# A change to a kernel

A Trainium2 kernel in raw Bass. Each change is traced through the code before it is run; then its result is given, and at the end why.

## The inputs

From the reference program:

~~~python
D_MODEL = 1024
BATCH = 1
SEQ = 512
DEPTH = 2
CHUNK = 64
Q_BLOCK = 128
DSA_Q_BLOCK = 64
ROPE_THETA = 10000.0
HEAD_DIM = 64
LN_EPS = 1e-5
DIFF_HEADS = 4
DIFF_V_DIM = 2 * HEAD_DIM
DSA_HEADS = 8
IDX_HEADS = 4
DSA_TOPK_MAX = 256
IDX_W_SCALE = (IDX_HEADS * HEAD_DIM) ** -0.5
FOX_HEADS = 8
N_BRANCH = 3
BRANCH_WIDTH = 512
N_EXPERTS = 32
N_GROUPS = 4
EXPERTS_PER_GROUP = N_EXPERTS // N_GROUPS
TOP_K = 2
D_EXPERT = 512
MOE_BLOCK = 128
DEEPNORM_ALPHA = (2 * DEPTH) ** 0.25
DEEPNORM_BETA = (8 * DEPTH) ** -0.25
DIFF_QK_WIDTH = DIFF_HEADS * 2 * HEAD_DIM
DIFF_V_WIDTH = DIFF_HEADS * DIFF_V_DIM
DSA_WIDTH = DSA_HEADS * HEAD_DIM
IDX_Q_WIDTH = IDX_HEADS * HEAD_DIM
FOX_WIDTH = FOX_HEADS * HEAD_DIM
IN_SPLITS = (DIFF_QK_WIDTH, DIFF_QK_WIDTH, DIFF_V_WIDTH,
             DSA_WIDTH, DSA_WIDTH, DSA_WIDTH,
             IDX_Q_WIDTH, HEAD_DIM, IDX_HEADS,
             FOX_WIDTH, FOX_WIDTH, FOX_WIDTH, FOX_HEADS,
             N_BRANCH * D_MODEL)
def setup_inputs(seed: int = 0) -> dict:
    key = jax.random.key(seed)
    ks = jax.random.split(key, 20)
    def nrm(k, shape, scale):
        return jax.random.normal(k, shape, jnp.float32) * scale
    x = nrm(ks[0], (BATCH, SEQ, D_MODEL), 1.0)
    offset = jax.random.randint(ks[1], (BATCH, 1), 0, SEQ, dtype=jnp.int32)
    positions = offset + jnp.arange(SEQ, dtype=jnp.int32)[None, :]
    return {
        'x': x,
        'positions': positions,
        'ln_in_g': 1.0 + nrm(ks[2], (D_MODEL,), 0.02),
        'ln_in_b': nrm(ks[3], (D_MODEL,), 0.02),
        'w_in': nrm(ks[4], (DEPTH, D_MODEL, IN_WIDTH), D_MODEL ** -0.5),
        'b_forget': 3.0 + nrm(ks[5], (DEPTH, FOX_HEADS), 0.5),
        'diff_lam': nrm(ks[6], (DEPTH, 4, HEAD_DIM), 0.1),
        'diff_norm_g': 1.0 + nrm(ks[7], (DEPTH, DIFF_V_DIM), 0.02),
        'w_br': nrm(ks[8], (DEPTH, N_BRANCH, BRANCH_WIDTH, D_MODEL),
                    BRANCH_WIDTH ** -0.5 * DEEPNORM_BETA),
        'w_o': nrm(ks[9], (DEPTH, D_MODEL, D_MODEL), D_MODEL ** -0.5 * DEEPNORM_BETA),
        'ln1_g': 1.0 + nrm(ks[10], (DEPTH, D_MODEL), 0.02),
        'ln1_b': nrm(ks[11], (DEPTH, D_MODEL), 0.02),
        'w_router': nrm(ks[12], (D_MODEL, N_EXPERTS), D_MODEL ** -0.5),
        'b_router': nrm(ks[13], (N_EXPERTS,), 0.01),
        'w_gate': nrm(ks[14], (DEPTH, N_EXPERTS, D_MODEL, D_EXPERT), D_MODEL ** -0.5),
        'w_up': nrm(ks[15], (DEPTH, N_EXPERTS, D_MODEL, D_EXPERT), D_MODEL ** -0.5),
        'w_down': nrm(ks[16], (DEPTH, N_EXPERTS, D_EXPERT, D_MODEL),
                      D_EXPERT ** -0.5 * DEEPNORM_BETA),
        'ln2_g': 1.0 + nrm(ks[17], (DEPTH, D_MODEL), 0.02),
        'ln2_b': nrm(ks[18], (DEPTH, D_MODEL), 0.02),
    }
def setup_inputs(seed=0):
    import zlib
    import numpy as np
    out = dict(_drawn_inputs(seed))
    spreads = {}
    factors = {'diff_norm_g': 3.552}
    for name, (base, spread) in spreads.items():
        noise = np.random.default_rng([zlib.crc32(name.encode()), seed]).standard_normal(out[name].shape)
        drawn = base * np.exp(spread * noise) if base else spread * noise
        out[name] = __import__('jax').numpy.asarray(drawn.astype(out[name].dtype))
    for name, factor in factors.items():
        out[name] = (out[name] * factor).astype(out[name].dtype)
    return out
~~~

## The kernel

This version passes the check below. Parts that the changes do not touch are left out, as marked.

~~~python
import math
from contextlib import ExitStack
import numpy as np
import concourse.bass as bass
from concourse import mybir
ALU = mybir.AluOpType
ACT = mybir.ActivationFunctionType
AX = mybir.AxisListType
F32 = mybir.dt.float32
BF16 = mybir.dt.bfloat16
I32 = mybir.dt.int32
F32R = mybir.dt.float32r
U32 = mybir.dt.uint32
P = 128
T = 512
NT = T // P
D = 1024
KD = D // P
DEPTH = 2
assert DEPTH == 2
HD = 64
# ... lines 22 to 24 left out
SCALE = HD ** -0.5
# ... lines 26 to 33 left out
BW = 512
KB = BW // P
IDX_H = 4
W_IN = 8012
COL = dict(dq=0, dk=512, dv=1024, sq=1536, sk=2048, sv=2560, iq=3072, ik=3328, iw=3392,
           fq=3396, fk=3908, fv=4420, ff=4932, g=4940)
# ... lines 40 to 49 left out
NTURN = NEXP // EPT
# ... lines 51 to 61 left out
    def __init__(self, book, name, sem, turns=NTURN):
        self.book, self.sem, self.turns = book, sem, turns
# ... lines 64 to 66 left out
        book.live[name] = self.n
    def tick(self, key=None, by=1):
        s = self.book.scope
        self.n[s] += by
        if key is not None:
            self.marks[key] = (s, self.n[s])
        return by
# ... lines 74 to 87 left out
    def at(self, key, l=0, i=NTURN - 1):
        s, n = self.marks.get(key, ("pre", 0))
        return self.value(s, n, l, i)
# ... lines 91 to 96 left out
        self.totals, self.marks, self.live, self.where, self.scope = {}, {}, {}, {}, "pre"
# ... lines 98 to 105 left out
        self.read = read
def trunk(nc, book, ins, out):
# ... lines 108 to 113 left out
    with ExitStack() as ctx:
        def sb(name, shape, dt=F32):
            return ctx.enter_context(nc.sbuf_tensor(name, shape, dt))
        def signal(name, turns=NTURN):
            return Signal(book, name, ctx.enter_context(nc.semaphore(name)), turns)
        ps = ctx.enter_context(nc.psum_tensor("ps", [P, 8, 512], F32))
        bank = [Bank(book, b, ps[:, b, :], ctx.enter_context(nc.semaphore(f"bank{b}_full")),
                     ctx.enter_context(nc.semaphore(f"bank{b}_read"))) for b in range(8)]
# ... lines 122 to 128 left out
        ring = sb("ring", [P, RING, PIECE])
# ... lines 130 to 144 left out
        br = sb("br", [P, NEXP])
        b_f = sb("b_f", [P, 1])
# ... lines 147 to 149 left out
        iw = sb("iw", [P, NT, IDX_H])
# ... lines 151 to 155 left out
        qT = scr[:, 0:2048].rearrange("p (b t) -> p b t", t=T)
# ... lines 157 to 169 left out
        wr = scr[:, 14336:14336 + KD * NEXP]
        relu = [scr[:, 14336:14848], scr[:, 14848:15360]]
        ffx, ffe = scr[0:8, 15360:15872], scr[0:8, 15872:16384]
        lamv = scr[:, 7680:7936].rearrange("p (a d) -> p a d", d=HD)
# ... lines 174 to 185 left out
        xT = [scr[:, 10240 + n * KD * C:10240 + (n + 1) * KD * C].rearrange("p (k c) -> p k c", c=C) for n in range(2)]
# ... lines 187 to 191 left out
        iwT = scr[0:IDX_H, 5120:5632]
# ... lines 193 to 237 left out
        small_land = signal("small_land")
# ... lines 239 to 241 left out
        hi_ready = signal("hi_ready")
        lo_ready = signal("lo_ready")
        unit_used = signal("unit_used")
        hT_hi_ready = signal("hT_hi_ready")
        wr_hi_ready = signal("wr_hi_ready")
        wr_ready = signal("wr_ready")
        dve_seq = signal("dve_seq")
        act_seq = signal("act_seq")
# ... lines 250 to 255 stand in the diff
        roped = signal("roped")
        turn_land = [signal(f"turn_land{n}") for n in range(2)]
        ffe_ready = signal("ffe_ready")
        ffl_ready = signal("ffl_ready")
        lam_prod = signal("lam_prod")
# ... lines 261 to 296 left out
        pieces = ["idx"]
        for b in BRANCHES:
            pieces += [b + "q", b + "k", b + "v", b + "g0", b + "g1", b + "br"]
        pieces += ["wo0", "wo1"]
        in_slot = {name: n % MRING for n, name in enumerate(pieces)}
        slots = [ring[:, s, :] for s in range(RING)]
# ... lines 303 to 316 stand in the diff
        def unit_part(part, name, q):
            k, c = raw_unit(name, q).shape[1:]
# ... lines 319 to 325 stand in the diff
                return ("g", name[0], 4 * int(name[2]) + q)
            return (name, q)
        def wait_unit_used(eng, name, q, l):
            key = unit_end(name, q)
            if key is None:
                eng.wait_ge(unit_used.sem, unit_used.at((name, q), l))
            else:
                b = book.where.get(key, 0)
                eng.wait_ge(bank[b].full.sem, bank[b].full.at(key, l))
        last_reader = {"wo0": ("m", NT - 1, 1), "wo1": ("m", NT - 1, 1)}
        for b in BRANCHES:
            last_reader[b + "br"] = ("br", b, KD - 1)
# ... lines 338 to 354 left out
        with nc.Block() as block:
            def over_load(sp, one, j, b):
# ... lines 357 to 359 left out
                for s, w in enumerate((w_gate, w_up, w_down)):
                    src = w[one, bass.ds(e, 1)].rearrange("o q p c -> p (o q c)")
# ... lines 362 to 382 left out
                book.scope = "tail"
                eng.reg_add(blocks_before[eng.engine], blocks_before[eng.engine], n_over)
            @block.sync
            def _(sp):
                book.scope = "pre"
# ... lines 388 to 395 stand in the diff
                    pos_land.sem, pos_land.tick("all", 16))
                sp.dma_start(cf[:, :], c_f32).then_inc(pos_land.sem, pos_land.tick("all", 16))
                sp.dma_start(h[:, :, :], x[0].rearrange("(t p) d -> p t d", p=P)).then_inc(
                    x_land.sem, x_land.tick("all", 16))
                for src, dst in ((c_bf16, cb[:, :]),
# ... lines 401 to 404 left out
                    sp.dma_start(dst, src).then_inc(const_land.sem, const_land.tick("all", 16))
                index_weights(slice(0, 1), "idx pre")
                count_blocks(sp)
                with sp.Fori(0, DEPTH) as l:
                    book.scope = "layer"
                    one = bass.ds(l, 1)
                    def multiplied(key, i=NTURN - 1):
                        b = book.where.get(key, 0)
                        sp.wait_ge(bank[b].full.sem, bank[b].full.at(key, l, i))
                        alone(sp)
                    def released(name):
# ... lines 416 to 422 stand in the diff
                            continue
                        s = in_slot[name]
                        if n == MRING:
                            sp.wait_ge(h_ready.sem, h_ready.start(l))
                            alone(sp)
                            for src, dst in (
                                    (b_forget[one, :].rearrange("o c -> c o"), b_f[FFT:FFT + 8, :]),
                                    (diff_lam[one].rearrange("o a d -> (o a d)").partition_broadcast(P),
                                     lamv[:, :, :].rearrange("p a d -> p (a d)")),
                                    (c_lam[one, :].rearrange("o c -> (o c)").partition_broadcast(P), laminit[:, :]),
                                    (diff_norm_g[one, :].rearrange("o c -> (o c)").partition_broadcast(P), norm_g[:, :])):
                                sp.dma_start(dst, src).then_inc(small_land.sem, small_land.tick("all", 16))
                        if n >= MRING:
                            released(pieces[n - MRING])
                        if name[1:] == "br":
                            parts = [(w_br[one, WBR[name[0]]].rearrange("o (k p) c -> p (o k) c", p=P), cols(s, KB))]
                        elif name[:2] == "wo":
                            r0 = int(name[2]) * BW
                            parts = [(w_o[one, r0:r0 + BW, :].rearrange("o (k p) c -> p (o k) c", p=P), cols(s, KB))]
                        else:
                            c = COL[name] if name in COL else COL["g"] + WBR[name[0]] * D + int(name[2]) * BW
                            parts = [(w_in[one, :, c:c + BW].rearrange("o (k p) c -> p (o k) c", p=P), cols(s))]
                        for src, dst in parts:
                            sp.dma_start(dst, src).then_inc(land[s].sem, land[s].tick(name, 16))
                    def expert_piece(n, key, e):
                        s, m = piece_slot(n), piece_of(n)[1]
                        src = (w_gate, w_up, w_down)[m][one, e].rearrange("o q p c -> p (o q c)")
# ... lines 450 to 453 left out
                    for n in range(XRING):
                        if n == 0:
                            multiplied(("o", "s", NSTEP - 1))
                        elif n == 1:
                            multiplied(("g", "s", KD - 1))
                        elif piece_slot(n) < MRING:
                            released([p_ for p_ in pieces if in_slot[p_] == piece_slot(n)][-1])
# ... lines 461 to 480 left out
                    overflow(sp, l, lambda j, b: over_load(sp, one, j, b))
# ... lines 482 to 489 left out
                    with sp.If(l < DEPTH - 1):
                        index_weights(slice(DEPTH - 1, DEPTH), "idx next")
# ... lines 492 to 501 left out
            def _(pe):
                mm = nc.tensor.matmul
                turn = {"pj": 0}
                def free(b, l=0, i=0):
                    pe.wait_ge(bank[b].read, bank[b].full.now(l, i))
                def filled(ins, b, key):
                    book.where[key] = b
                    ins.then_inc(bank[b].full.sem, bank[b].full.tick(key))
                def in_sbuf(b, key, l=0, i=NTURN - 1):
                    pe.wait_ge(bank[b].read, bank[b].full.at(key, l, i))
                def transpose_tile(key, t, l=0):
                    pe.wait_ge(h_ready.sem, h_ready.at((key, t), l))
                    for half in range(2):
                        b = 2 * (t % 2) + half
                        free(b, l)
                        for k in range(4):
                            kd = 4 * half + k
                            ins = nc.tensor.transpose(bank[b].t[:, k * P:(k + 1) * P],
                                                      h[:, t, kd * P:(kd + 1) * P], ident)
                        filled(ins, b, (key, t, half))
# ... lines 522 to 524 left out
                def split_product(out, a, b, first, last):
                    mm(out, a[0], b[1], start=first, stop=False)
                    mm(out, a[1], b[0], start=False, stop=False)
                    return mm(out, a[0], b[0], start=False, stop=last)
                def unit(name, q, l):
                    pe.wait_ge(lo_ready.sem, lo_ready.start(l) if unit_no[name, q] < 2 else lo_ready.at((name, q), l))
                    parts = [unit_part(part, name, q) for part in (w_hi, w_lo)]
                    return lambda k, c=slice(None): [part[:, k, c] for part in parts]
                def hT(k, c=slice(None)):
                    return hT_hi[:, k, c], hT_lo[:, k, c]
                def project(key, l, name, q, b=None):
                    if b is None:
                        b = turn["pj"] % 4
                        turn["pj"] += 1
                    w = unit(name, q, l)
                    free(b, l)
                    for k in range(KD):
                        ins = split_product(bank[b].t, w(k), hT(k), k == 0, k == KD - 1)
                    filled(ins, b, key)
                def projected(keys, l, name, first=0):
                    for n, key in enumerate(keys):
                        if n >= first:
                            project(key, l, name, n)
                def landed(name, l):
# ... lines 549 to 563 stand in the diff
                            pe.wait_ge(iwT_ready.sem, iwT_ready.at("iwT", l))
                            alone(pe)
                            free(6, l)
                            alone(pe)
                            for u in range(NT):
                                ins = nc.tensor.transpose(bank[6].t[:, u * IDX_H:(u + 1) * IDX_H], iwT[:, tok(u)],
                                                          ident[0:IDX_H, 0:IDX_H])
                            filled(ins, 6, "iw")
                        for hd in range(IDX_H):
                            free(hd, l)
                            rows = slice(HD * (hd % 2), HD * (hd % 2) + HD)
                            ins = mm(bank[hd].t[:, 0:width(t)], iqT[rows, hd // 2, tok(t)],
                                     ikT[rows, 0:width(t)], start=True, stop=True)
                            filled(ins, hd, ("logit", t, hd))
                    turn["pj"] = 0
# ... lines 579 to 585 stand in the diff
                    for q in range(4):
                        w = unit(name, q, l)
                        for t in range(NT):
                            b = (first + t) % 4
                            if q == 0:
                                free(b, l)
                            for k in range(2):
                                ins = split_product(bank[b].t, hT(2 * q + k, tok(t)), w(k), q + k == 0, q + k == 4)
# ... lines 594 to 597 left out
                def attention(br, l):
                    if br == "f":
                        pe.wait_ge(cum_ready.sem, cum_ready.at("cum", l))
                    else:
                        pe.wait_ge(roped.sem, roped.at((br + "k", KB - 1), l))
                    if br == "s":
                        pe.wait_ge(keep_ready.sem, keep_ready.at("keep", l))
                    for t in range(NT):
                        in_sbuf(book.where[(br + "v", t)], (br + "v", t), l)
                    def scores(n):
# ... lines 608 to 612 left out
                        for j in range(2):
                            rows = slice(HD * j, HD * j + HD)
                            mm(bank[2 * (n % 2) + j].t[:, 0:W], qT[rows, p, tok(t)], kT[rows, p, 0:W], start=True,
# ... lines 616 to 638 left out
                    def gate_half(n):
                        c, part = divmod(n, 2)
                        w = unit(br + "g" + str(c // 4), c % 4, l)
                        if part == 0:
                            free(6, l)
                        for k in range(part * KD // 2, (part + 1) * KD // 2):
                            ins = split_product(bank[6].t, w(k), hT(k), k == 0, k == KD - 1)
                        if part:
                            filled(ins, 6, ("g", br, c))
                    def values(n):
# ... lines 649 to 651 left out
                        if br == "d":
                            in_sbuf(pt_bank(br, 0), ("pt", br, n, 0), l)
# ... lines 654 to 656 left out
                        else:
                            for j in range(2):
                                in_sbuf(4 + j, ("pt", br, n, j), l)
                            for k in range(t + 1):
                                for j in range(2):
                                    ins = mm(bank[b].t[j * HD:(j + 1) * HD, 0:P],
                                             v[:, k, (2 * p + j) * HD:(2 * p + j + 1) * HD],
# ... lines 664 to 669 left out
                        filled(nc.tensor.transpose(bank[b].t[:, 0:P], onorm[n % 2], ident), b, ("on", n))
# ... lines 671 to 774 left out
                def expert_turn(l, i):
# ... lines 776 to 793 left out
                    def narrow(e):
# ... lines 795 to 797 left out
                        in_sbuf(3 + 2 * n, ("ht", e), l, i)
# ... lines 799 to 822 left out
                pe.wait_ge(const_land.sem, const_land.at("all"))
                transpose_h("ln0")
                pe.wait_ge(wr_ready.sem, wr_ready.at("wr"))
                for b in range(4, 8):
                    pe.sem_inc(bank[b].full.sem, bank[b].full.tick())
                    pe.sem_inc(bank[b].read, 1)
                pe.sem_inc(over_y.sem, over_y.tick())
                count_blocks(pe)
                with pe.Fori(0, DEPTH) as l:
                    book.scope = "layer"
                    for b in range(4):
                        pe.wait_ge(bank[b].read, bank[b].full.now(l))
# ... lines 835 to 848 left out
                    for b in range(8):
                        pe.wait_ge(bank[b].read, bank[b].full.now(l))
# ... lines 851 to 854 left out
            def _(act):
                rope_n = [0]
                split = [0]
                def filled(b, key, l=0, i=NTURN - 1):
                    act.wait_ge(bank[b].full.sem, bank[b].full.at(key, l, i))
                def in_sbuf(b, key, l=0, i=NTURN - 1):
                    act.wait_ge(bank[b].read, bank[b].full.at(key, l, i))
                def copy(dst, b, src, scale=1.0):
                    nc.scalar.activation(dst, src, ACT.Copy, scale=scale).then_inc(bank[b].read, 1)
                def take_hT(key, l=0, tiles=range(NT)):
                    for t in tiles:
                        for half in range(2):
                            b = 2 * (t % 2) + half
                            filled(b, (key, t, half), l)
                            nc.scalar.activation(hT_hi[:, 4 * half:4 * half + 4, tok(t)], bank[b].t.rearrange(
                                "p (k c) -> p k c", c=P), ACT.Copy).then_inc(hT_hi_ready.sem,
                                                                            hT_hi_ready.tick((key, t, half)))
                def split_to(last, l):
                    while split[0] <= unit_no[last]:
                        name, q = units[split[0]]
                        s = in_slot[name]
                        act.wait_ge(land[s].sem, land[s].start(l) if name == "idx" else land[s].at(name, l))
                        if split[0] >= 2:
                            wait_unit_used(act, *units[split[0] - 2], l)
                        nc.scalar.activation(unit_part(w_hi, name, q), raw_unit(name, q), ACT.Copy).then_inc(
                            hi_ready.sem, hi_ready.tick((name, q)))
                        split[0] += 1
                def split_first(when, l=0):
                    s = in_slot["idx"]
                    for q in range(2):
                        act.wait_ge(land[s].sem, land[s].at("idx " + when, l))
                        nc.scalar.activation(unit_part(w_hi, "idx", q), raw_unit("idx", q), ACT.Copy).then_inc(
                            hi_ready.sem, hi_ready.tick((when, q)))
                def take_z(key, l, scale=1.0, after=None):
                    r = rope_n[0]
                    rope_n[0] += 1
                    b = book.where.get(key, 0)
# ... lines 892 to 899 stand in the diff
                            turn_land[r % 2].sem, turn_land[r % 2].tick(r, 16))
                def plain(key, dst, l, sc):
                    b = book.where.get(key, 0)
                    filled(b, key, l)
                    copy(dst, b, bank[b].t, sc)
# ... lines 905 to 912 left out
                def take_projections(br, l):
                    if br != "f":
                        for c in (KD - 2, KD - 1):
                            before = BRANCHES[BRANCHES.index(br) - 1]
                            in_sbuf(c % 4, ("br", before, c), l)
                    for what in "qk":
                        for n in range(KB):
                            key = (br + what, n)
# ... lines 921 to 927 stand in the diff
                                if key == ("fq", 2):
                                    logarithm(l)
                            else:
                                take_z(key, l, sc)
                    split_to((br + "g0", 0), l)
                    for t in range(NT):
                        b = book.where.get((br + "v", t), 0)
                        filled(b, (br + "v", t), l)
                        copy(v[:, t, :], b, bank[b].t)
                    split_to((br + "g0", 1), l)
                def attention(br, l):
                    first = unit_no[br + "g0", 0]
                    for n in range(NSTEP + 4):
                        if n < NSTEP:
# ... lines 942 to 946 left out
                            for j in range(2):
                                b = 2 * (n % 2) + j
                                nc.scalar.activation(pbuf[:, n % 2, j, 0:W], bank[b].t[:, 0:W], ACT.Exp,
                                                     bias=neg_max[n % 2][:, j:j + 1],
                                                     accum_out=psum_row[n % 2][:, j:j + 1]).then_inc(bank[b].read, 1)
                        if 2 <= n < NSTEP + 2:
# ... lines 953 to 957 left out
                            copy(ptb[:, m % 2, 0:width(tile_of(m))], b, bank[b].t[:, 0:width(tile_of(m))])
                        if n < NSTEP and n % 2:
                            filled(6, ("g", br, n // 2), l)
                            copy(gate[:, n // 2, :], 6, bank[6].t)
                        if 3 <= n < NSTEP + 3:
# ... lines 963 to 968 left out
                            else:
                                copy(oT[:, m // NT, tok(tile_of(m))], b, bank[b].t[:, 0:P])
                        if br == "d" and n >= 4:
# ... lines 972 to 974 left out
                            copy(oT[:, m // NT, tok(tile_of(m))], b, bank[b].t[:, 0:P])
                        if n < NSTEP and n % 2:
                            split_to(units[first + min(n // 2 + 2, KD - 1)], l)
                def gates(br, l):
                    first = unit_no[br + "g0", 0]
                    in_sbuf(6, ("g", br, KD - 1), l)
                    alone(act)
                    for c in range(KD):
                        nc.scalar.activation(gate[:, c, :], gate[:, c, :], ACT.Sigmoid).then_inc(
                            gate_ready.sem, gate_ready.tick((br, c)))
                        if c in (1, 3):
                            split_to(units[min(first + KD + c // 2, len(units) - 1)], l)
# ... lines 987 to 990 left out
                act.wait_ge(const_land.sem, const_land.at("all"))
                nc.scalar.activation(wr_hi[:, 0:KD * NEXP], wr, ACT.Copy).then_inc(wr_hi_ready.sem, wr_hi_ready.tick("wr"))
                split_first("pre")
                take_hT("ln0")
                count_blocks(act)
                with act.Fori(0, DEPTH) as l:
                    book.scope = "layer"
                    rope_n[0] = 0
                    act.wait_ge(h_ready.sem, h_ready.start(l))
# ... lines 1000 to 1009 stand in the diff
                            filled(hd, ("logit", t, hd), l)
                            if m >= 2:
                                act.wait_ge(dve_seq.sem, dve_seq.at(("weighed", m - 2), l))
                            nc.scalar.activation(relu[m % 2][:, 0:width(t)], bank[hd].t[:, 0:width(t)],
                                                 ACT.Relu).then_inc(bank[hd].read, 1)
# ... lines 1015 to 1021 left out
                    nc.scalar.activation(affT, bank[4].t[0:NEXP, :], ACT.Sigmoid).then_inc(
                        bank[4].read, 1)
                    act.wait_ge(rows_written.sem, rows_written.at("all", l))
                    nc.scalar.activation(h[:, :, :], h[:, :, :], ACT.Copy, scale=ALPHA).then_inc(
                        h_scaled.sem, h_scaled.tick("h"))
                    with act.Fori(0, NTURN) as i:
# ... lines 1028 to 1034 left out
                        def y_out(e):
# ... lines 1036 to 1041 left out
                            copy(ysb[n], 6 + n, bank[6 + n].t)
# ... lines 1043 to 1053 left out
                    for t in range(NT // 2, NT):
                        act.wait_ge(got_land[t][0].sem, got_land[t][0].at("y", l))
                        nc.scalar.activation(got[t][0], got[t][0], ACT.Copy, scale=wts_keep[:, 0, t:t + 1]).then_inc(
# ... lines 1057 to 1062 left out
            def _(dve):
# ... lines 1064 to 1068 left out
                def filled(b, key, l=0, i=NTURN - 1):
                    dve.wait_ge(bank[b].full.sem, bank[b].full.at(key, l, i))
                def in_sbuf(b, key, l=0, i=NTURN - 1):
                    dve.wait_ge(bank[b].read, bank[b].full.at(key, l, i))
                def split_to(last, l):
                    while split[0] <= unit_no[last]:
                        name, q = units[split[0]]
                        dve.wait_ge(hi_ready.sem, hi_ready.at((name, q), l))
                        V.tensor_tensor(unit_part(w_lo, name, q), raw_unit(name, q),
                                        unit_part(w_hi, name, q).bitcast(F32), ALU.subtract).then_inc(
                            lo_ready.sem, lo_ready.tick((name, q)))
                        split[0] += 1
                def take_hT(key, t, l):
                    for half in range(2):
                        b = 2 * (t % 2) + half
                        dst = slice(4 * half, 4 * half + 4), tok(t)
                        dve.wait_ge(hT_hi_ready.sem, hT_hi_ready.at((key, t, half), l))
                        V.tensor_tensor(hT_lo[:, dst[0], dst[1]], bank[b].t.rearrange("p (k c) -> p k c", c=P),
                                        hT_hi[:, dst[0], dst[1]].bitcast(F32), ALU.subtract).then_inc(bank[b].read, 1)
                def split_first(when, l=0):
                    for q in range(2):
                        dve.wait_ge(hi_ready.sem, hi_ready.at((when, q), l))
                        V.tensor_tensor(unit_part(w_lo, "idx", q), raw_unit("idx", q),
                                        unit_part(w_hi, "idx", q).bitcast(F32), ALU.subtract).then_inc(
                            lo_ready.sem, lo_ready.tick((when, q)))
                def layer_norm(key, l, source):
                    def moments_of(t):
                        if key != "ln1":
                            source(t)
                        for half in range(2):
                            if key == "ln1":
                                source(t, half)
                            ins = V.bn_stats(stats[:, t, half, :], h[:, t, half * 512:(half + 1) * 512])
                            ins.then_inc(dve_seq.sem, dve_seq.tick())
                            if key == "ln1" and half == 0 and t:
# ... lines 1104 to 1109 left out
                        V.tensor_scalar(lameps[:, t:t + 1], moments[:, t, 1:2], EPS, None, ALU.add).then_inc(
                            moments_ready.sem, moments_ready.tick((key, t)))
                    def normalise(t):
# ... lines 1113 to 1117 left out
                        V.scalar_tensor_tensor(h[:, t, :], h[:, t, :], rstd[:, t:t + 1], ln_b,
                                               ALU.mult, ALU.add).then_inc(h_ready.sem, h_ready.tick((key, t)))
# ... lines 1120 to 1134 left out
                def rope(r, key, src_key, dst, l):
                    zb = book.where.get(src_key, 0)
                    in_sbuf(zb, src_key, l)
# ... lines 1138 to 1140 left out
                    V.tensor_tensor(dst, r1, r2, ALU.add).then_inc(roped.sem, roped.tick(("n", r)))
                    roped.marks[key] = roped.marks[("n", r)]
                    dve.wait_ge(roped.sem, roped.now(l))
                def index_scores(l):
                    m = 0
                    for t in range(1, NT):
                        W = width(t)
                        for hd in range(IDX_H):
                            in_sbuf(hd, ("logit", t, hd), l)
                            w1 = iw[:, t, hd:hd + 1]
                            if hd == 0:
                                ins = V.tensor_scalar(score[t], relu[m % 2][:, 0:W], w1, None, ALU.mult)
                            else:
                                ins = V.scalar_tensor_tensor(score[t], relu[m % 2][:, 0:W], w1, score[t], ALU.mult,
                                                             ALU.add)
                            link(ins, l, key=("weighed", m))
# ... lines 1157 to 1163 stand in the diff
                    dve.wait_ge(ffl_ready.sem, ffl_ready.at("ffl", l))
                    link(V.scalar_tensor_tensor(ffx, ffx, 0.0, ffe, ALU.min, ALU.subtract), l)
                    link(V.memset(c_parts, 0.0), l)
                    link(V.tensor_tensor_scan(cT, zeros[0:8, 0:1].to_broadcast([8, T]), ffx, 0.0, ALU.add, ALU.add), l)
                    rest = cT
# ... lines 1169 to 1192 left out
                def attention(br, l):
# ... lines 1194 to 1201 left out
                    def normalise(n):
# ... lines 1203 to 1206 left out
                        in_sbuf(b, ("score", br, n, 0), l)
                        in_sbuf(b + 1, ("score", br, n, 1), l)
                        link(V.reciprocal(r, psum_row[n % 2]), l)
                        if br == "d":
                            link(V.tensor_tensor(rcl[n % 2], r[:, 1:2], neg_lam, ALU.mult), l)
                            link(V.tensor_scalar(pb[1], pb[1], rcl[n % 2], None, ALU.mult), l)
                            V.scalar_tensor_tensor(pb[0], pb[0], r[:, 0:1], pb[1], ALU.mult, ALU.add).then_inc(
# ... lines 1214 to 1218 left out
                    def take_probs(n):
# ... lines 1220 to 1223 left out
                        V.tensor_copy(ptb[:, n % 2, 512:512 + W], bank[5].t[:, 0:W]).then_inc(bank[5].read, 1)
                    def head_norm(n):
# ... lines 1226 to 1228 left out
                        V.scalar_tensor_tensor(onorm[n % 2], bank[b].t[:, 0:P], rms[n % 2], norm_g[:, :], ALU.mult,
                                               ALU.mult).then_inc(bank[b].read, 1)
                    for n in range(NSTEP + 3):
# ... lines 1232 to 1239 left out
                        if 2 <= n < NSTEP and n % 2 == 0:
                            split_to(units[first + min(n // 2 + 1, KD - 1)], l)
                def gated_sum(br, l):
                    first = unit_no[br + "g0", 0]
                    for c in range(KD):
# ... lines 1245 to 1250 left out
                        V.tensor_tensor(dst, gate[:, c, :], bank[b].t, ALU.mult).then_inc(bank[b].read, 1)
                        in_sbuf(b, ("br", br, c), l)
                        if br != BRANCHES[0]:
                            V.tensor_tensor(yT[:, c, :], yT[:, c, :], prod, ALU.add).then_inc(
# ... lines 1255 to 1258 left out
                def mixer_rows(l):
                    def source(t, half):
# ... lines 1261 to 1263 left out
                        V.scalar_tensor_tensor(hh, hh, ALPHA, bank[b].t, ALU.mult, ALU.add).then_inc(
# ... lines 1265 to 1267 left out
                def route(l):
# ... lines 1269 to 1273 left out
                    V.tensor_copy(aff, bank[6].t[:, 0:P].rearrange("p (t e) -> p t e", e=NEXP)).then_inc(bank[6].read, 1)
# ... lines 1275 to 1307 left out
                    V.tensor_tensor(both, hot[:, 0], hot[:, 1], ALU.add).then_inc(hot_ready.sem, hot_ready.tick("hot"))
# ... lines 1309 to 1316 left out
                    V.tensor_scalar(ovc, bank[5].t[:, P:P + NEXP], -0.5 - 0.5 * C, 1.0 / C, ALU.add, ALU.mult).then_inc(
# ... lines 1318 to 1323 left out
                    L(V.tensor_scalar(quo, rank, 0.5 - 0.5 * C, 1.0 / C, ALU.add, ALU.mult))
                    L(V.tensor_scalar(quo, quo, MAGIC, None, ALU.add))
                    N(V.tensor_scalar(r8b, rank, float(C), None, ALU.is_ge))
                    N(V.tensor_scalar(quo, quo, MAGIC, None, ALU.subtract))
                    L(V.tensor_tensor_scan(cum, zeros[:, 0:NEXP], ovc, 0.0, ALU.add, ALU.add))
# ... lines 1329 to 1331 left out
                    L(V.tensor_reduce(bas, pick2, AX.X, ALU.add))
                    L(V.scalar_tensor_tensor(r8a, bas, float(NEXP - 1), quo, ALU.add, ALU.add))
                    L(V.tensor_tensor(r8a, r8a, eidf, ALU.subtract))
                    L(V.tensor_tensor(r8a, r8a, r8b, ALU.mult))
                    L(V.tensor_tensor(r8a, r8a, eidf, ALU.add))
                    L(V.scalar_tensor_tensor(slotf, quo, -float(C), rank, ALU.mult, ALU.add))
# ... lines 1338 to 1348 left out
                def schedule(l):
# ... lines 1350 to 1354 left out
                    L(V.tensor_reduce(schedf[:, 1:1 + NOV], ovt, AX.X, ALU.add))
# ... lines 1356 to 1358 left out
                def indices(l):
# ... lines 1360 to 1363 left out
                    V.scalar_tensor_tensor(x_at, at, 0.5, second, ALU.mult, ALU.add).then_inc(
                        dve_seq.sem, dve_seq.tick())
                    V.scalar_tensor_tensor(y_at, at, half_less, empty, ALU.add, ALU.add).then_inc(bank[5].read, 1)
                    dve.wait_ge(dve_seq.sem, dve_seq.now(l))
                    in_sbuf(5, "places", l)
                    V.scalar_tensor_tensor(x_at, x_at, -0.5, empty, ALU.add, ALU.add).then_inc(
# ... lines 1370 to 1373 left out
                def combine(l):
                    def source(t):
                        if t < NT // 2:
# ... lines 1377 to 1379 left out
                            link(V.scalar_tensor_tensor(h[:, t, :], got[t][0], wts_keep[:, 0, t:t + 1], h[:, t, :],
                                                        ALU.mult, ALU.add), l)
# ... lines 1382 to 1385 left out
                        V.scalar_tensor_tensor(h[:, t, :], got[t][1], wts_keep[:, 1, t:t + 1], h[:, t, :],
                                               ALU.mult, ALU.add).then_inc(got_used.sem, got_used.tick(t))
# ... lines 1388 to 1390 left out
                dve.wait_ge(pos_land.sem, pos_land.at("all"))
                link(V.tensor_copy(z[0], r1.bitcast(I32)))
                link(V.tensor_scalar(z[0], z[0], inv_freq, None, ALU.mult))
                link(V.tensor_scalar(r2, z[0], 1 / (2 * math.pi), MAGIC, ALU.mult, ALU.add))
                link(V.tensor_scalar(r2, r2, MAGIC, None, ALU.subtract))
                for c in (C1, C2, C3):
                    link(V.scalar_tensor_tensor(z[0], r2, -c, z[0], ALU.mult, ALU.add))
                link(V.tensor_scalar(z[1], z[0], math.pi / 2, None, ALU.add))
                link(V.tensor_scalar(r2, z[1], math.pi, -2 * math.pi, ALU.is_gt, ALU.mult))
                link(V.tensor_tensor(z[1], z[1], r2, ALU.add))
# ... lines 1401 to 1403 left out
                dve.wait_ge(x_land.sem, x_land.at("all"))
                dve.wait_ge(const_land.sem, const_land.at("all"))
# ... lines 1406 to 1408 left out
                V.tensor_tensor(wr_lo[:, 0:KD * NEXP], wr, wr_hi[:, 0:KD * NEXP].bitcast(F32), ALU.subtract).then_inc(
                    wr_ready.sem, wr_ready.tick("wr"))
                for part in (wr_hi, wr_lo):
                    V.memset(part[:, KD * NEXP:WRW].bitcast(F32), 0.0).then_inc(wr_ready.sem, wr_ready.tick("wr"))
                layer_norm("ln0", 0, lambda t: None)
                dve.wait_ge(pool_seq.sem, pool_seq.at("zeros"))
                count_blocks(dve)
                with dve.Fori(0, DEPTH) as l:
                    book.scope = "layer"
# ... lines 1418 to 1432 stand in the diff
                    in_sbuf(6, "iw", l)
                    index_scores(l)
                    for m in range(12):
                        split_to(units[unit_no["fq", 2] + m], l)
                        if m == 0:
                            dve.wait_ge(small_land.sem, small_land.at("all", l))
                            pairs = lamv[:, :, :].rearrange("p (a b) d -> p a b d", b=2)
                            link(V.tensor_tensor(pairs[:, :, 0, :], pairs[:, :, 0, :], pairs[:, :, 1, :], ALU.mult), l)
                            V.tensor_reduce(lamw[:, 2:4], pairs[:, :, 0, :], AX.X, ALU.add).then_inc(
# ... lines 1442 to 1448 left out
                    for br_ in BRANCHES:
                        if br_ != "f":
                            for what, dst in (("q", qT), ("k", kT)):
                                for n in range(KB):
                                    split_to(units[unit_no[br_ + what, n] + 2], l)
                                    rope(r, (br_ + what, n), (br_ + what, n), dst[:, n, :], l)
                                    r += 1
                            split_to((br_ + "g0", 1), l)
# ... lines 1457 to 1462 left out
                    def rows(e, i=0):
                        n = e % 2
                        filled(n, ("x", e), l, i)
                        V.tensor_copy(xT[n], bank[n].t.rearrange("p (k c) -> p k c", c=C)).then_inc(bank[n].read, 1)
                    rows(0)
                    rows(1)
                    with dve.Fori(0, NTURN) as i:
                        book.scope = "pair"
                        def hidden(e):
# ... lines 1472 to 1474 left out
                            V.tensor_tensor(hid[n], act_g[n], bank[b].t[C:2 * C, :], ALU.mult).then_inc(bank[b].read, 1)
                        def hidden_T(e):
# ... lines 1477 to 1479 left out
                            V.tensor_copy(hidT[n], bank[b].t[:, 0:FE * C].rearrange("p (k c) -> p k c", c=C)).then_inc(
                                bank[b].read, 1)
# ... lines 1482 to 1506 left out
            def _(pool):
# ... lines 1508 to 1520 left out
                def column(now, idx, blk, l=0, i=NTURN - 1):
                    G.tensor_copy(now, idx[:, blk]).then_inc(pool_seq.sem, pool_seq.tick())
                    pool.wait_ge(pool_seq.sem, pool_seq.now(l, i))
                    alone(pool)
                def over_column(now, idx, j, step, b):
                    G.tensor_copy(now, idx[:, bass.ds(j + NEXP, 1)]).then_inc(over_col.sem, over_col.tick())
# ... lines 1527 to 1544 left out
                pool.wait_ge(const_land.sem, const_land.at("all"))
# ... lines 1546 to 1548 left out
                with pool.Fori(0, DEPTH) as l:
                    book.scope = "layer"
                    for n in range(NSTEP):
                        pool.wait_ge(ssq_ready.sem, ssq_ready.at(n, l))
                        alone(pool)
                        G.tensor_scalar(rms_t[n % 2], ssq[n % 2], 1.0 / P, EPS, ALU.mult, ALU.add).then_inc(
# ... lines 1555 to 1564 left out
                    for t in range(NT):
# ... lines 1566 to 1568 left out
                        pool.dma_start(h_rows[tok(t), :], h[:, t, :]).then_inc(
                            rows_written.sem, rows_written.tick("all", 16))
                    norm_params("ln2", ln2_g, ln2_b, l)
                    pool.wait_ge(rows_written.sem, rows_written.at("all", l))
# ... lines 1573 to 1581 left out
                    with pool.Fori(0, NTURN) as i:
# ... lines 1583 to 1589 left out
                        def store(e):
                            n = e % 2
                            pool.wait_ge(bank[6 + n].read, bank[6 + n].full.at(("y", e), l, i))
# ... lines 1593 to 1625 left out
                    for t in range(NT):
                        if NT // 2 <= t + 1 < NT:
                            pool.wait_ge(got_weighed.sem, got_weighed.at(t + 1, l))
                            alone(pool)
                            G.tensor_tensor(h[:, t + 1, :], got[t + 1][0], h[:, t + 1, :], ALU.add).then_inc(
# ... lines 1631 to 1664 left out
    book = Book()
# ... lines 1666 to 1675 left out
~~~

## The check

Each version is built for the chip and then run in the instruction-level simulator with its race detector on. The run must end, and the outputs must be finite and agree with the reference within bounds. A version can fail by a data race, a semaphore race, a deadlock, NaN or inf, wrong values, a read of memory that it has not written, or a refusal by the build. The simulator fills memory that was never written with NaN and refuses most reads of bytes that still belong to an earlier tile.

## Change 1, to the kernel above

~~~diff
--- before.py
+++ after.py
@@ -250,6 +250,7 @@
         pool_seq = signal("pool_seq")
         moments_ready = signal("moments_ready")
         iwT_ready = signal("iwT_ready")
+        ik_copied = signal("ik_copied")
         rstd_ready = signal("rstd_ready")
         h_ready = signal("h_ready")
         angle_ready = signal("angle_ready")
@@ -303,14 +304,14 @@
         slots += [xslot[:, 0, :], xslot[:, 1, :], scr[:, 0:PIECE], wslot[:, :]]
         def cols(slot, k0=KD):
             return slots[slot].rearrange("p (k c) -> p k c", k=k0)
-        IDX_W, IWT, FFT = 424, 32, 64
+        IDX_W, IWT, FFT = 360, 64, 96
         idx_cols = ring[:, in_slot["idx"], 0:KD * IDX_W].rearrange("p (k c) -> p k c", c=IDX_W)
-        units = [(name, q) for name in pieces if name[1:] != "br" and name[:2] != "wo" for q in range(4)]
+        units = [(name, q) for name in pieces if name[1:] != "br" and name[:2] != "wo" for q in range(3 if name == "idx" else 4)]
         unit_no = {unit: n for n, unit in enumerate(units)}
         def raw_unit(name, q):
             w = cols(in_slot[name])
             if name == "idx":
-                return idx_cols[:, :, q * P:(q + 1) * P] if q < 3 else idx_cols[:, :, 352:IDX_W]
+                return idx_cols[:, :, q * P:min((q + 1) * P, IDX_W)]
             if name[1:] == "v":
                 return w[:, 2 * q:2 * q + 2, :]
             return w[:, :, q * P:(q + 1) * P]
@@ -319,7 +320,7 @@
             return part[:, unit_no[name, q] % 2, 0:k * c].rearrange("p (k c) -> p k c", c=c)
         def unit_end(name, q):
             if name == "idx":
-                return ("iq0", "iq1", "ik", "iwff")[q]
+                return ("iq0", "iq1", "ik")[q]
             if name[1:] == "v" and q < 3:
                 return None
             if name[1] == "g":
@@ -388,8 +389,8 @@
                 def index_weights(one, key):
                     s = in_slot["idx"]
                     for src, dst in ((w_in[one, :, COL["iq"]:COL["iw"]], idx_cols[:, :, 0:320]),
-                                     (w_in[one, :, COL["ik"]:COL["iw"] + 32], idx_cols[:, :, 320:416]),
-                                     (w_in[one, :, COL["ff"]:COL["ff"] + 8], idx_cols[:, :, 416:424])):
+                                     (w_in[one, :, COL["iw"]:COL["iw"] + 32], idx_cols[:, :, 320:352]),
+                                     (w_in[one, :, COL["ff"]:COL["ff"] + 8], idx_cols[:, :, 352:360])):
                         sp.dma_start(dst, src.rearrange("o (k p) c -> p (o k) c", p=P)).then_inc(
                             land[s].sem, land[s].tick(key, 16))
                 sp.dma_start(r1.bitcast(I32), positions[0].partition_broadcast(P)).then_inc(
@@ -416,7 +417,7 @@
                         if name in last_reader:
                             multiplied(last_reader[name])
                         else:
-                            sp.wait_ge(lo_ready.sem, lo_ready.at((name, 3), l))
+                            sp.wait_ge(lo_ready.sem, lo_ready.at((name, 2 if name == "idx" else 3), l))
                             alone(sp)
                     for n, name in enumerate(pieces):
                         if name == "idx":
@@ -549,15 +550,16 @@
                     s = in_slot[name]
                     pe.wait_ge(land[s].sem, land[s].at(name, l))
                 def index_logits(l):
-                    projected(["iq0", "iq1", "ik"], l, "idx")
-                    w = unit("idx", 3, l)
+                    projected(["iq0", "iq1"], l, "idx")
+                    w = unit("idx", 2, l)
                     b = turn["pj"] % 4
                     turn["pj"] += 1
                     free(b, l)
                     for k in range(KD):
-                        ins = split_product(bank[b].t[0:IDX_W - 352, :], w(k), hT(k), k == 0, k == KD - 1)
-                    filled(ins, b, "iwff")
-                    project(("fq", 0), l, "fq", 0, 4)
+                        ins = split_product(bank[b].t[0:IDX_W - 2 * P, :], w(k), hT(k), k == 0, k == KD - 1)
+                    filled(ins, b, "ik")
+                    for n in range(2):
+                        project(("fq", n), l, "fq", n, 4 + n)
                     pe.wait_ge(roped.sem, roped.at("ik", l))
                     for t in range(1, NT):
                         if t == 2:
@@ -579,7 +581,7 @@
                 def queries_keys_values(br, l):
                     for what in "qk":
                         name = br + what
-                        projected([(name, n) for n in range(KB)], l, name, int(name == "fq"))
+                        projected([(name, n) for n in range(KB)], l, name, 2 * int(name == "fq"))
                     name = br + "v"
                     first = turn["pj"]
                     turn["pj"] += NT
@@ -892,8 +894,14 @@
                     filled(b, key, l)
                     if r >= 2:
                         act.wait_ge(roped.sem, roped.at(("n", r - 2), l))
-                    copy(z[r % 2], b, bank[b].t, scale)
-                    in_sbuf(b, key, l)
+                    if key == "ik":
+                        for half in range(2):
+                            nc.scalar.activation(z[r % 2][half * HD:(half + 1) * HD, :], bank[b].t[0:HD, :],
+                                                 ACT.Copy).then_inc(ik_copied.sem, ik_copied.tick("ik"))
+                        act.wait_ge(ik_copied.sem, ik_copied.at("ik", l))
+                    else:
+                        copy(z[r % 2], b, bank[b].t, scale)
+                        in_sbuf(b, key, l)
                     alone(act)
                     for p0 in range(0, P, 32):
                         act.dma_start(z_turned[r % 2][p0:p0 + 32, :], z[r % 2][p0 ^ 32:(p0 ^ 32) + 32, :]).then_inc(
@@ -921,7 +929,7 @@
                             split_to(units[unit_no[key] + 2], l)
                             sc = SCALE if what == "q" else 1.0
                             if br == "f":
-                                if key != ("fq", 0):
+                                if key not in (("fq", 0), ("fq", 1)):
                                     plain(key, (qT if what == "q" else kT)[:, n, :], l, sc)
                                 if key == ("fq", 1):
                                     exponents(l)
@@ -1000,10 +1008,13 @@
                     act.wait_ge(dve_seq.sem, dve_seq.at("trig"))
                     split[0] = 2
                     for n, key in enumerate(("iq0", "iq1", "ik")):
-                        split_to(("idx", min(n + 2, 3)), l)
+                        if n < 2:
+                            split_to(units[n + 2], l)
                         take_z(key, l)
                     split_to(("fq", 1), l)
                     plain(("fq", 0), qT[:, 0, :], l, SCALE)
+                    split_to(("fq", 2), l)
+                    plain(("fq", 1), qT[:, 1, :], l, SCALE)
                     m = 0
                     for t in range(1, NT):
                         for hd in range(IDX_H):
@@ -1157,7 +1168,7 @@
                             m += 1
                         link(V.tensor_tensor(score[t][:, t * P:W], score[t][:, t * P:W], chunk_mask, ALU.add), l)
                 def forget_parts(l):
-                    in_sbuf(book.where.get("iwff", 0), "iwff", l)
+                    in_sbuf(book.where.get("ik", 0), "ik", l)
                     V.scalar_tensor_tensor(ffe, ffx, -1.0, ffx, ALU.mult, ALU.min).then_inc(
                         ffe_ready.sem, ffe_ready.tick("ffe"))
                 def forget_sums(l):
@@ -1418,15 +1429,15 @@
                     split[0] = 2
                     for r, (key, dst) in enumerate((("iq0", iqT[:, 0, :]), ("iq1", iqT[:, 1, :]), ("ik", ikT))):
                         split_to(units[r + 2], l)
+                        if key == "ik":
+                            b_iw = book.where.get("ik", 0)
+                            dve.wait_ge(ik_copied.sem, ik_copied.at("ik", l))
+                            V.tensor_scalar(iwT, bank[b_iw].t[IWT:IWT + IDX_H, :], (IDX_H * HD) ** -0.5, None,
+                                            ALU.mult).then_inc(iwT_ready.sem, iwT_ready.tick("iwT"))
+                            dve.wait_ge(small_land.sem, small_land.at("all", l))
+                            V.tensor_scalar(ffx, bank[b_iw].t[FFT:FFT + 8, :], b_f[FFT:FFT + 8, 0:1], None,
+                                            ALU.add).then_inc(bank[b_iw].read, 1)
                         rope(r, key, key, dst, l)
-                    split_to(("fq", 1), l)
-                    b_iw = book.where.get("iwff", 0)
-                    filled(b_iw, "iwff", l)
-                    V.tensor_scalar(iwT, bank[b_iw].t[IWT:IWT + IDX_H, :], (IDX_H * HD) ** -0.5, None,
-                                    ALU.mult).then_inc(iwT_ready.sem, iwT_ready.tick("iwT"))
-                    dve.wait_ge(small_land.sem, small_land.at("all", l))
-                    V.tensor_scalar(ffx, bank[b_iw].t[FFT:FFT + 8, :], b_f[FFT:FFT + 8, 0:1], None, ALU.add).then_inc(
-                        bank[b_iw].read, 1)
                     filled(6, "iw", l)
                     V.tensor_copy(iw[:, :, :], bank[6].t[:, 0:NT * IDX_H].rearrange("p (t c) -> p t c", c=IDX_H)).then_inc(
                         bank[6].read, 1)
~~~

### Trace

1. Hunks in order.
 - New semaphore `ik_copied`.
 - `IDX_W, IWT, FFT` become 360, 64, 96; "idx" has three units and `raw_unit` clips at 360.
 - `unit_end` drops "iwff".
 - The three index DMAs fill columns 0:320, 320:352 and 352:360 of `idx_cols`.
 - `released("idx")` waits on unit 2.
 - PE: `ik` is one product of rows 0:104. `fq0` and `fq1` go to banks 4 and 5, and `projected` starts "fq" at 2.
 - ACT `take_z`: `ik` is copied twice into the halves of `z`.
 - ACT skips `fq1` in the projections and copies it before the logits.
 - DVE: `forget_parts` waits on "ik"; `iwT` and `ffx` are computed before the rope of `ik`.

2. Column layout. `COL["iq"]:COL["iw"]` is 3072:3392, 320 columns: iq 0:256, ik 256:320. The next DMA takes 3392:3424, 32 columns, into 320:352. The last takes 8 into 352:360. Unit 2 covers 256:360, 104 columns. Its output rows are 0:64 ik, 64:68 iw, 96:104 ff. That matches `IWT = 64` and `FFT = 96`. All 360 columns are written before `land` is complete, and there are still three DMAs under one key.

3. Shapes. `unit_part` lays out 8*104 = 832 elements, below the 1024 of other units. The output `bank[b].t[0:IDX_W - 2 * P, :]` is 360-256 = 104 rows, equal to the weight columns, and 512 wide, one bank. `b_f[FFT:FFT + 8, :]` is partitions 96:104 of a [P,1] tensor. The load on sync and the DVE read both use `FFT`, so they move together.

4. Are the shifted copies legal? ACT reads PSUM partitions 0:64 and writes `z` at 0:64, then 64:128. DVE reads PSUM at 64 (4 rows) and 96 (8 rows) and writes partition 0. Starts are at multiples of 32, outputs are fp32 in SBUF, and each DVE instruction has one PSUM tensor. Row 64 onward of `z` now gets the second copy of ik that duplicate weight columns gave before. The scale default was 1.0, so nothing is lost.

5. Bank holding ik. `turn["pj"]` gives iq0 bank 0, iq1 bank 1, ik bank 2. Could ACT and DVE collide there? The Trainium skill's PSUM page makes any two engines on one bank and quadrant an error. DVE runs `dve.wait_ge(ik_copied.sem, ik_copied.at("ik", l))` first. Both ticks use the key "ik", so the mark is the second one: 2 in layer 0, 4 in layer 1 by total per layer. Both ACT reads are finished before DVE touches the bank.

6. Read count of bank 2. One `filled(ins, b, "ik")` gives one full tick. The ACT copies increment `ik_copied` only, so the single `bank[b_iw].read` increment comes from `ffx`. Counts stay equal. PE's `free(2, l)` for logit head 2 thus follows `ffx`, which followed both ACT reads. The earlier `iwT` read is on the same in-order engine, and PE also passes its completion before the "iw" transpose. Logit head 2 of t = 1 comes before that, though; does only queue order cover it? VectorE is strict FIFO, and the increment is on the later instruction of that queue. The replaced code had this same pair on bank 3, freed for head 3 by `ffx` alone. Held instructions are in play: the second reads start quadrant 3 after quadrant 2, so by the held rule of the VectorE page it starts only after the first has finished. This closes.

7. `z` for ik. ACT waits `ik_copied` itself before its DMAs, so the swapped halves read landed data. DVE's `rope` does `in_sbuf(zb, src_key, l)`, which waits for its own `ffx` increment; DVE has already passed `ik_copied`. No self-deadlock: `ffx` is issued before the rope. Reuse of `z[0]` for r = 2 is guarded by `roped.at(("n", 0))`.

8. Split order, by hand. Units: 0 idx0, 1 idx1, 2 idx2, 3 fq0, 4 fq1, 5 fq2.
 - ACT n=0: splits 2 after iq0 is full, then takes iq0. n=1: splits 3 after iq1 is full, then takes iq1. n=2: takes ik, with no split.
 - `split_to(("fq", 1))`: splits 4 after ik is full.
 - `plain fq0`, then splits 5 after fq0 is full, then `plain fq1`.
 - DVE r=0 lowers 2, r=1 lowers 3, r=2 lowers 4.

9. Deadlock? PE ik needs low part 2: DVE r=0, before any rope. PE fq0 needs low part 3: DVE r=1, whose predecessor rope 0 needs ACT's iq0 take. DVE r=2 waits `hi_ready` of fq1, issued after ACT's ik take, which needs PE ik and rope 0 only. PE fq1 needs low part 4, which is then available; ACT's `plain fq1` follows. DVE's `ffx` waits `small_land`, issued at `n == MRING` before `released("idx")`, after `h_ready.start(l)` only. `released("idx")` needs low part 2, early. No cycle.

10. After this, ACT enters the logits. DVE waits `filled(6, "iw")`; PE reaches that transpose at t=2, after four t=1 logits whose banks 0 to 3 are free. ACT blocks at m=2 on ("weighed", 0), but PE needs no further relu before bank 6. DVE then copies `iw` and proceeds. The removed `split_to(("fq", 1), l)` on DVE is covered by r=2, and m=0 lowers unit 5, already raised.

11. Double buffering. Unit 5 reuses half 1 after fq0 (unit 3) is full; unit 6 waits for fq1 via key ("fq", 1), which `filled` records in bank 5. The later `split_to(units[unit_no[key] + 2], l)` at fq0 is a no-op and at fq1 splits unit 6. Neither projection is copied twice: `key not in (("fq", 0), ("fq", 1))`.

12. Bank 5. `free(5, l)` waits for all prior reads, and ACT's `plain` gives the one read increment through `book.where`. The value banks shift from first 7 to first 6, but readers use `book.where` for (br + "v", t), and `free(b, l)` guards each. The printed fixed-bank users wait by key.

13. Moved writes. `qT[:, 1, :]` is `scr` columns 512:1024, now written while the logits still need `iqT` and `ikT`. `iwT` (5120:5632) and `ffx` (15360:15872) are now written before the ik rope reads `z` and `r1`/`r2`. Would any of these alias? The layouts of `iqT`, `ikT`, `z`, `r1` are left out. `z` and the rope scratch work while `qT` is live in other branches, so they cannot share `qT`. `relu` starts at 14336 and ends at 15360. The rest stays unseen and gives no fault.

14. `forget_parts` waits for the "ik" read, which is the `ffx` increment, so its input is complete. No printed use of "iwff", index unit 3 or the old width remains.

15. Weighing. No printed line gives a fault. The riskiest new access is the two-engine read of the ik bank, closed by the `ik_copied` wait before DVE's `iwT`. Residual risk is aliasing in `scr`. The forecast is that the version passes.

Verdict before the run: it passes the check (chance of passing: 80 in 100).

### Result

The version passed the check.

## Why change 1 passed

A near version failed with a data race:

~~~text
RaceCondition: Single-core race (core 0)
WRITE(ring) without proper synchronization with prior op READ(ring) which is DVE instruction #47, but this WRITE is only synchronized with DVE instructions through #44. The current op is SDMA packets on HWDGE queue of SP (qSPDynamicHW) engines 0,1,2,3,4,5,6,7,8,9,10,11,12,13,14,15 (#17 on engine 0).
Prior Instruction I-7485 : DVE TensorTensor wait:S[hi_ready]>=1 out=[dt.float32r@w_lo_set:[[2048, 128], [1, 1024]]] in=[dt.float32@ring_set:[[16384, 128], [360, 8], [1, 128]], dt.float32@w_hi_set:[[2048, 128], [1, 1024]]] op=AluOpType.subtract  update:S[lo_ready]++1
[cut]
~~~

From that version to this one:

~~~diff
--- before.py
+++ after.py
@@ -418,5 +418,5 @@
                             multiplied(last_reader[name])
                         else:
-                            sp.wait_ge(lo_ready.sem, lo_ready.at((name, 3), l))
+                            sp.wait_ge(lo_ready.sem, lo_ready.at((name, 2 if name == "idx" else 3), l))
                             alone(sp)
                     for n, name in enumerate(pieces):
~~~

The most fragile place is the sync queue's release of the "idx" ring slot. The change leaves "idx" with three units, so the DVE never ticks a mark ("idx", 3).

The book does not complain about a missing mark: `s, n = self.marks.get(key, ("pre", 0))` yields a count of zero in scope "pre". The near version's `lo_ready.at((name, 3), l)` therefore asked for nothing from any index subtract. Once `h_ready.start(l)` was reached, SP could start the next piece's load into that slot.

The message shows this: an SP DMA does WRITE(ring), ordered only through DVE #44, against DVE #47. The printed prior instruction is the subtract reading `ring_set` with pattern [360, 8], [1, 128], a 128-column index unit. Its `hi_ready` >= 1 fits `split_first`.

In this version `2 if name == "idx" else 3` names the last unit. Its tick rides on the DVE subtract that reads columns 256:360. That subtract follows both earlier index subtracts in the DVE's FIFO, and it waits on `hi_ready`, so the ScalarE reads of the slot are finished too. The rule comes from the code (the default in `at`), and the message confirms the effect.

On a chip. No chip run of this version is shown, and a pass in the simulator leaves that open.

The trace in hindsight. The forecast was right. Step 9 came nearest the cause with `released("idx")` needing low part 2, but treated it only as a deadlock question. Step 14 noted that no printed use of index unit 3 remains. Neither said that a missing mark silently becomes a zero wait, so the slot's protection was not traced. Step 13 rested on left-out layouts and a guess about `z` and `qT`; in the simulator the pass settles that aliasing doubt, as it does the bank 2 handover of steps 5 and 6.

To carry over. When a change reduces the number of units under a name, check every wait that names the last unit by a fixed index, and check what the lookup returns for a key that is no longer ticked: here it is a wait on zero, not an error.
